# A change to a kernel

A Trainium2 kernel in raw Bass. Each change is traced through the code before it is run; then its result is given, and at the end why.

## The inputs

From the reference program:

~~~python
D_MODEL = 1024
BATCH = 1
SEQ = 512
DEPTH = 1
D_FF = 2816
ROPE_THETA = 10000.0
NORM_EPS = 1e-6
Q_BLOCK = 128
H_A = 8
Q_LORA = 384
KV_LORA = 256
D_NOPE = 64
D_ROPE_A = 32
D_V_A = 64
H_IDX = 8
D_IDX = 32
TOPK_MAX = 256
DIL_PAIRS = ((128, 1), (512, 4), (2048, 16))
N_GROUPS_B = 3
H_B = 4
D_HEAD_B = 64
N_MOD = 9
COLS = (Q_LORA, KV_LORA, D_ROPE_A, D_IDX, H_IDX, 3 * N_GROUPS_B * H_B * D_HEAD_B, 2 * D_MODEL)
D_IN = sum(COLS)
WIDTH_A = H_A * D_V_A
WIDTH_B = H_B * D_HEAD_B
CHUNK = 64
HG_HEADS = 8
HG_DK = 128
HG_DV = D_MODEL // HG_HEADS
HG_KW = HG_HEADS * HG_DK
HG_VW = HG_HEADS * HG_DV
FOX_HEADS = 8
FOX_DH = 128
FOX_W = FOX_HEADS * FOX_DH
MEM_LEN = 256
MEM_HEADS = 4
MEM_DH = D_MODEL // MEM_HEADS
N_BRANCH = 2
EPS = 1e-6
IN_SPLITS = [HG_KW, HG_KW, HG_VW, HG_VW, FOX_W, FOX_W, FOX_W, FOX_HEADS, N_BRANCH * D_MODEL]
IN_COLS = sum(IN_SPLITS)
IN_OFFSETS = list(np.cumsum(IN_SPLITS)[:-1])
_drawn_inputs = setup_inputs
def setup_inputs(seed=0):
    out = dict(first_inputs(seed))
    for name, value in second_inputs(seed + 1).items():
        if name != "x":
            out[name + "_2"] = value
    return out
def setup_inputs(seed=0):
    import zlib
    import numpy as np
    out = dict(_drawn_inputs(seed))
    spreads = {}
    factors = {'g_pre_ffn1': 2.804,
     'g_post_ffn1': 3.782,
     'g_pre_ffn2': 4.129,
     'g_post_ffn2': 5.679,
     'b_gate_2': 8.0,
     'ffn2_pre_g_2': 3.133,
     'ffn2_post_g_2': 4.302}
    for name, (base, spread) in spreads.items():
        noise = np.random.default_rng([zlib.crc32(name.encode()), seed]).standard_normal(out[name].shape)
        drawn = base * np.exp(spread * noise) if base else spread * noise
        out[name] = __import__('jax').numpy.asarray(drawn.astype(out[name].dtype))
    for name, factor in factors.items():
        out[name] = (out[name] * factor).astype(out[name].dtype)
    return out
~~~

## The kernel

This version passes the check below. Parts that the changes do not touch are left out, as marked.

~~~python
import math
from dataclasses import dataclass
import concourse.bass as bass
import numpy as np
from concourse import mybir
F32 = mybir.dt.float32
F32R = mybir.dt.float32r
I32 = mybir.dt.int32
U32 = mybir.dt.uint32
ALU = mybir.AluOpType
ACT = mybir.ActivationFunctionType
AX = mybir.AxisListType
P = 128
S = 512
D = 1024
FF = 2816
DB = D // P
FB = FF // P
TT = S // P
CH = 2048
# ... lines 21 to 28 left out
BY_DVE = 6
# ... lines 30 to 32 left out
H_A, H_IDX, H_B, HG, FOX, MEM_H, MEM = 8, 8, 4, 8, 8, 4, 256
class Signal:
    def __init__(self, nc, name, known):
        self.sem, self.n, self.at, self.known = nc.alloc_semaphore("s_" + name), 0, {}, known
    def of(self, stage):
        return Stage(self, stage)
    def up(self, *key, by=1):
        assert key not in self.at, key
        self.n += by
        self.at[key] = self.n
        return self.sem, by
# ... lines 44 to 48 left out
    def up(self, *key, by=1):
        return self.whole.up(self.stage, *key, by=by)
# ... lines 51 to 94 left out
    at, n = {}, 0
    for name, a in c.items():
        at[name] = n
        n += a.shape[1]
    return np.concatenate([a.astype(f32) for a in c.values()], 1), at
CONSTS, CONST_AT = constants()
def build(nc, io, known):
    pe, act, dve, pool, sp = nc.tensor, nc.scalar, nc.vector, nc.gpsimd, nc.sync
    book = {}
    def signal(name):
        book[name] = Signal(nc, name, known.get(name))
        return book[name]
    def sb(name, shape, dt, kb):
        return nc.alloc_sbuf_tensor_at(name, shape, dt, offset=512 + int(round(kb * 1024)))
# ... lines 109 to 111 left out
    AHI = sb("AHI", [P, DB, S], F32R, 64)
    ALO = sb("ALO", [P, DB, S], F32R, 80)
    ONES = sb("ONES", [P, P], F32, 96)
    IDENT = sb("IDENT", [P, P], F32, 96.5)
# ... lines 116 to 123 left out
    R = 104
    PS = nc.alloc_psum_tensor("PS", [P, 8, S], F32)
# ... lines 126 to 134 left out
    freed, count = {}, {"fed": 0, "taken": 0}
    def feed():
        n = count["fed"]
        if n == n_chunks:
            return
        count["fed"] += 1
        act.wait_ge(loaded[n % SLOTS], 16 * (n // SLOTS + 1))
        act.activation(WHI[:, n % SLOTS], RAW[:, n % SLOTS], ACT.Copy).then_inc(*w_high.up(n))
    def take():
        n = count["taken"]
        count["taken"] += 1
        pe.wait_ge(*w_low(n))
        return n, n % SLOTS
# ... lines 148 to 159 left out
    A = [(AHI[:, k], ALO[:, k]) for k in range(DB)]
    def three(out, slot, cols, x, first, last):
        hi, lo = x
        pe.matmul(out, WHI[:, slot, cols], hi, start=first, stop=False)
        pe.matmul(out, WHI[:, slot, cols], lo, start=False, stop=False)
        return pe.matmul(out, WLO[:, slot, cols], hi, start=False, stop=last)
    def linear(out, slot, at, step, rhs, width=P):
# ... lines 167 to 221 left out
    def residual(r, order, gain, SQ, between=(None, None), then=None, fill=None):
# ... lines 223 to 270 left out
        def on_dve():
# ... lines 272 to 281 left out
            def part(d):
# ... lines 283 to 290 left out
            def add(d):
# ... lines 292 to 323 left out
    MWF, MW = sb("MWF", [P, M_FIRST, D], F32, R), sb("MW", [P, MBLK, D], F32, R + 99)
# ... lines 325 to 342 left out
    def mod_first_weigh(n):
        b0, nb = GROUPS[n]
        part = [MWF[:, b0:b0 + nb, k * P:(k + 1) * P] for k in range(BY_DVE)]
# ... lines 346 to 351 left out
    def mod_weigh(n):
        part = [MW[:, :, k * P:(k + 1) * P] for k in range(DB)]
# ... lines 354 to 430 left out
    g_mm, u_mm, sg, tz, z_sum, z_hi, z_lo = (signal(n) for n in ("g_mm", "u_mm", "sg", "tz", "z_sum", "z_hi", "z_lo"))
# ... lines 432 to 434 left out
    def ffn(k, s, r, gain, before=None, then=None):
# ... lines 436 to 584 left out
    def gated_sum(m, rhs_a, rhs_b, SG, TZ, ZH, ZL, bias, first=None, ready_a=None):
# ... lines 586 to 602 left out
        def on_act():
# ... lines 604 to 606 left out
            for i in range(DB):
                for f in range(2):
                    act.wait_ge(*g_mm(m, i, f))
                    if i:
                        act.wait_ge(*tz(m, i - 1, f))
                    act.activation(SG[:, f], PS[:, f], ACT.Sigmoid, bias=bias(f, i)).then_inc(*sg.up(m, i, f))
                    feed()
                act.wait_ge(*z_sum(m, i))
                act.activation(ZH[:, i], TZ[:, 0], ACT.Copy).then_inc(*z_hi.up(m, i))
        def on_dve():
            if first:
                first[2]()
            for i in range(DB):
                for f in range(2):
                    dve.wait_ge(*sg(m, i, f))
                    dve.wait_ge(*u_mm(m, i, 1 - f))
                    if i and f == 0:
                        dve.wait_ge(*z_lo(m, i - 1))
                    dve.tensor_tensor(TZ[:, f], PS[:, 2 + f], SG[:, f], ALU.mult).then_inc(*tz.up(m, i, f))
                dve.wait_ge(*tz(m, i, 1))
                dve.tensor_tensor(TZ[:, 0], TZ[:, 0], TZ[:, 1], ALU.add).then_inc(*z_sum.up(m, i))
                dve.wait_ge(*z_hi(m, i))
                dve.tensor_tensor(ZL[:, i], TZ[:, 0], ZH[:, i].bitcast(F32), ALU.subtract).then_inc(*z_lo.up(m, i))
# ... lines 630 to 632 left out
    def square_linear(r, rhs, ready, mid=None, pairs=range(4), m=None):
        if m is not None:
            for f in range(2):
                pe.wait_ge(*sg(m, DB - 1, f))
        for c in pairs:
            n, slot = take()
            if c == 0:
                for q, x in enumerate(rhs):
                    pe.wait_ge(*ready(q))
                    for f in range(2):
                        at = q * 2 * P + f * P
                        y = three(PS[:, f], slot, slice(at, at + P), x, q == 0, q == len(rhs) - 1)
                        if q == len(rhs) - 1:
                            y.then_inc(*y_mm.up(r, f))
                freed[n] = y_mm(r, 1)
                continue
            for f in range(2):
                linear(PS[:, 2 * c + f], slot, f * P, 2 * P, rhs).then_inc(*y_mm.up(r, 2 * c + f))
            freed[n] = y_mm(r, 2 * c + 1)
            if c == 1 and mid:
                mid()
# ... lines 654 to 657 left out
    def mixer1():
        CQH, CQL = (sb(n, [P, 3, S], F32R, R + at) for n, at in (("CQH", 0), ("CQL", 6)))
        CKH, CKL = (sb(n, [P, 2, S], F32R, R + at) for n, at in (("CKH", 12), ("CKL", 16)))
        QKB = sb("QKB", [P, 12, S], F32, R + 20)
        VB = sb("VB", [P, 4, 768], F32, R + 44)
# ... lines 663 to 666 left out
        WID = sb("WID", [P, TT, H_IDX], F32, R + 65.5625)
# ... lines 668 to 673 left out
        WORK = sb("WORK", [P, 9 * P], F32, R + 84)
# ... lines 675 to 693 left out
        vb_mm, vb_copy, iq_mm, iq_copy, rot_mm, rot_a, rot_b, rot_out = (signal(n) for n in (
# ... lines 695 to 706 left out
        def rotated(key, bank, w, rhs, n=P):
            pe.matmul(PS[0:n, bank], w, rhs, start=True, stop=True).then_inc(*rot_mm.up(key))
        def rotate(key, x, bank, cos, sin, out, rows=slice(0, P)):
# ... lines 710 to 713 left out
            dve.tensor_tensor(T1[rows, :], x[rows, :], cos[rows, :], ALU.mult).then_inc(*rot_a.up(key))
            dve.tensor_tensor(T2[rows, :], PS[rows, bank], sin[rows, :], ALU.mult).then_inc(*rot_b.up(key))
            dve.wait_ge(*rot_a(key))
            dve.wait_ge(*rot_b(key))
            dve.tensor_tensor(out, T1[rows, :], T2[rows, :], ALU.add).then_inc(*rot_out.up(key))
# ... lines 719 to 726 left out
        def copy_vb(c, r, bank):
            act.wait_ge(*vb_mm(c, r))
            act.activation(VB[:, r, c * 256:(c + 1) * 256], PS[:, bank, 0:256], ACT.Copy).then_inc(*vb_copy.up(c, r))
        def on_pe():
# ... lines 731 to 755 left out
            pe.wait_ge(*vb_copy(0, 0))
            project_vb(0, 2, slot, 5)
            pe.wait_ge(*vb_copy(0, 1))
# ... lines 759 to 773 left out
            pe.wait_ge(*vb_copy(0, 2))
            rotated("ki", 5, ROT_KI, MISC[:, :])
            pe.wait_ge(*vb_copy(0, 3))
# ... lines 777 to 784 left out
            for u, (h, i) in enumerate(INDEXED):
                n, rows = (i + 1) * P, slice(32 * (h % 4), 32 * (h % 4) + 32)
# ... lines 787 to 790 left out
            for j in range(6):
                n, slot = take()
                for f in range(2):
# ... lines 794 to 802 left out
                    linear(PS[:, 4 + b % 4], slot, f * P, 2 * P, A).then_inc(*qkb_mm.up(b))
# ... lines 804 to 815 left out
        def on_act():
            act.wait_ge(*a_lo(1, DB - 1))
            act.dma_start(POSI[:, :], io["positions"]).then_inc(*in_pos.up(by=16))
            for dst, name in ((INV, "inv"), (ROTQ, "rot_q")):
                c = CONST_AT[name]
                act.dma_start(dst[:, :], io["consts"][:, c:c + dst.shape[-1]]).then_inc(*in_pick.up(name, by=16))
            for j, name in enumerate(("rot32", "rot64", "pick_ki", "rot_ki", "pick_kr", "rot_kr")):
                c = CONST_AT[name]
                act.dma_start(PICK[:, j], io["consts"][:, c:c + P]) \
                    .then_inc(*(in_pick.up(by=16) if j == 5 else in_pick.up(name, by=16)))
# ... lines 826 to 832 left out
            act.activation(MISC[:, :], PS[:, 5], ACT.Copy).then_inc(*misc.up())
# ... lines 834 to 845 left out
            for b in range(5):
                hi, d = ((CQH, b) if b < 3 else (CKH, b - 3))
                act.wait_ge(*lora_t(b))
                act.activation(hi[:, d], XT[:, b % 2], ACT.Copy).then_inc(*lora_hi.up(b))
# ... lines 850 to 852 left out
            for f in range(2):
                act.wait_ge(*iq_mm(f))
                act.wait_ge(*lora_lo(4 - f))
                act.activation(XT[:, f], PS[:, f], ACT.Copy).then_inc(*iq_copy.up(f))
# ... lines 857 to 867 left out
            for j in range(6):
                for f in range(2):
                    b = 2 * j + f
                    act.wait_ge(*qkb_mm(b))
                    act.activation(QKB[:, b], PS[:, 4 + b % 4], ACT.Copy).then_inc(*qkb_copy.up(b))
                feed()
        def on_dve():
# ... lines 875 to 878 left out
            for j in range(2):
                dve.tensor_scalar(ANG[:, :], PS[:, 7], INV[:, j:j + 1], None, ALU.mult).then_inc(*angle.up(j))
                dve.wait_ge(*angle(j))
                for n, shift in enumerate((0.0, 0.25)):
# ... lines 883 to 890 left out
                    for c, part in enumerate(TURN):
                        dve.scalar_tensor_tensor(out=REST[:, n], in0=TURNF[:, :], scalar=-part, in1=src,
                                                 op0=ALU.mult, op1=ALU.add).then_inc(*angle.up(j, n, c))
# ... lines 894 to 913 left out
            for b in range(5):
# ... lines 915 to 918 left out
                dve.tensor_tensor(lo[:, d], XT[:, b % 2], hi[:, d].bitcast(F32), ALU.subtract).then_inc(*lora_lo.up(b))
# ... lines 920 to 925 left out
            for u, (h, i) in enumerate(INDEXED):
                n, dst, w = (i + 1) * P, WORK[:, tile_cols(i)], WID[:, i, h:h + 1]
                dve.wait_ge(*isc_relu(u))
                if h == 0:
                    dve.tensor_scalar(dst, RL[:, u % 2, 0:n], w, None, ALU.mult).then_inc(*work.up(u))
                else:
                    dve.wait_ge(*work(u - 3))
                    dve.scalar_tensor_tensor(out=dst, in0=RL[:, u % 2, 0:n], scalar=w, in1=dst,
                                             op0=ALU.mult, op1=ALU.add).then_inc(*work.up(u))
            for i in range(1, TT):
                diag = WORK[:, tile_cols(i)][:, i * P:(i + 1) * P]
                dve.wait_ge(*work(len(INDEXED) - TT + i))
                dve.tensor_tensor(diag, diag, CAUSAL[:, :], ALU.add).then_inc(*top.up(i, "diag"))
# ... lines 939 to 955 left out
            m.then_inc(*kr_set.up())
            for b in range(12):
                dve.wait_ge(*qkb_copy(b))
                rotate(("qkb", b), QKB[:, b], b % 2, COS32, SIN32, QKB[:, b])
        on_pe()
        on_act()
        on_dve()
        VP = [sb("VP", [P, TT, P], F32, R + 75), sb("VP2", [P, TT, P], F32, 102)]
        SM = sb("SM", [P, 2, 10 * P], F32, R + 77)
# ... lines 965 to 970 stand in the diff
        def scores_of(f, i):
            bank, at = ((0, 3 * P), (1, 0), (0, 0), (2, 0))[i]
            return PS[:, 3 * f + bank, at:at + (i + 1) * P]
        def bank_of(i):
            return i or 2
        def heads_on_pe():
            chunks = {}
            def project_q(p, f):
                if f == 0:
                    chunks["heads"] = take()
                n, slot = chunks["heads"]
                if p >= 2:
                    pe.wait_ge(*vb_copy(1 + (p - 2) // 2, p % 2 * 2 + f))
                elif p:
                    pe.wait_ge(*rot_b(("q", 0, f)))
                elif f == 0:
# ... lines 987 to 1011 left out
            def values_b(p):
# ... lines 1013 to 1016 left out
                for f in range(2):
                    if p < NP - 1:
                        pe.wait_ge(*rot_b(("q", p + 1, f)))
                    else:
                        pe.wait_ge(*vb_copy(c, f))
# ... lines 1022 to 1024 left out
            def weigh(p):
                pe.wait_ge(*kr_set())
                pe.wait_ge(*k_copy(p, 1))
                for f in range(2):
# ... lines 1029 to 1033 left out
                    elif f == 0:
                        pe.wait_ge(*oa_lo(p - 1))
# ... lines 1036 to 1076 left out
        def heads_on_act():
            act.preload_act_table_set("exp_and_others")
            def copy_q(p):
                for f in range(2):
# ... lines 1081 to 1085 left out
                    act.activation(XT[0:D_QK, f], PS[0:D_QK, 6 + f], ACT.Copy).then_inc(*q_copy.up(p, f))
            def copy_k(p):
# ... lines 1088 to 1092 left out
                for f in range(2):
                    act.activation(KF[0:NOPE, f], PS[f * NOPE:(f + 1) * NOPE, 6], ACT.Copy).then_inc(*k_copy.up(p, f))
# ... lines 1095 to 1106 left out
            def copy_turned(p, f):
# ... lines 1108 to 1111 left out
                for i in ORDER:
                    act.wait_ge(*turn_mm(p, f, bank_of(i)))
                    act.activation(PT[:, 0:i + 1, i * P:(i + 1) * P],
                                   scores_of(f, i).rearrange("p (j q) -> p j q", q=P), ACT.Copy) \
# ... lines 1116 to 1119 left out
            feed()
            for p in range(NP):
                more = p < NP - 1
# ... lines 1123 to 1127 left out
                if more:
                    copy_k(p + 1)
                copy_turned(p, 1)
                if more:
                    copy_v(p + 1)
                act.wait_ge(*oa_mm(p, 1))
                act.activation(OAH[:, p], PS[:, 0], ACT.Copy).then_inc(*oa_hi.up(p))
                if more:
                    feed()
                for f in range(2):
# ... lines 1138 to 1143 stand in the diff
                    dve.wait_ge(*q_copy(p, f))
                    if p:
                        dve.wait_ge(*at_mm(p - 1, f, ORDER[-1]))
                    rotate(("q", p, f), XT[:, f], 6 + f, COSQ, SINQ, QF[0:D_QK, f], rows=slice(0, D_QK))
            def weigh(p, f):
                st = STAT[:, 32 * f:32 * f + 32]
                if p:
                    dve.wait_ge(*turn_mm(p - 1, f, ORDER[-1]))
                for i in ORDER:
                    n, c = (i + 1) * P, AT[i]
                    dve.wait_ge(*at_mm(p, f, bank_of(i)))
                    dve.memset(st[:, 12 + i:13 + i], 0.0)
                    dve.tensor_tensor_reduce(SM[:, f, c:c + n], scores_of(f, i), SEL[:, c:c + n],
                                             -D_QK ** -0.5, 3e38, ALU.add, ALU.min, st[:, i:i + 1]) \
# ... lines 1158 to 1164 left out
            for i in range(1, TT):
                dve.wait_ge(*sel(i))
            turn_q(0)
            for p in range(NP):
                weigh(p, 0)
                weigh(p, 1)
                dve.wait_ge(*oa_hi(p))
                dve.tensor_tensor(OAL[:, p], PS[:, 0], OAH[:, p].bitcast(F32), ALU.subtract).then_inc(*oa_lo.up(p))
                if p < NP - 1:
                    turn_q(p + 1)
# ... lines 1175 to 1216 stand in the diff
                pe.wait_ge(*ptb_copy(n, 1))
                if hp == 1 and r == 0 and f == 0:
                    pe.wait_ge(*ob_lo(0))
# ... lines 1220 to 1240 stand in the diff
                    st = STAT[:, 32 * u:32 * u + 32]
                    act.wait_ge(*b_low(n, 1))
                    act.activation(SMB[:, u], SMB[:, u], ACT.Exp, bias=st[:, 1:2], scale=-1.0, accum_out=st[:, 2:3]) \
                        .then_inc(*b_exp.up(n))
                if 0 < n <= NU:
                    m, u = n - 1, (n - 1) % 2
# ... lines 1247 to 1260 stand in the diff
                if n < NU:
                    (hp, r, f), u = UNITS[n], n % 2
                    st = STAT[:, 32 * u:32 * u + 32]
# ... lines 1264 to 1274 stand in the diff
                    dve.reciprocal(st[:, 3:4], st[:, 2:3]).then_inc(*b_inv.up(n))
                    dve.wait_ge(*b_inv(n))
                    dve.tensor_scalar(SMB[:, u], SMB[:, u], st[:, 3:4], None, ALU.mult).then_inc(*b_p.up(n))
                if n - 2 in (7, 15):
# ... lines 1279 to 1299 stand in the diff
            return sb(name, shape, dt, R + kb)
        OBH, OBL, OAR = at("OBH2", [P, DB, S], 0, F32R), at("OBL2", [P, DB, S], 16, F32R), at("OAR", [P, HG, S], 32)
        FQ, FK, FV = at("FQ", [P, S], 48), at("FK", [P, S], 50), at("FV", [P, TT, P], 52)
        MASKC, NEGC, PICKH = at("MASKC", [P, 10 * P], 54), at("NEGC", [P, S], 59), at("PICKH", [P, P], 61)
        LEVELS, RESET = at("LEVELS", [P, 8, P], 61.5), at("RESET", [P, S], 65.5)
        XC = [at("XC0", [P, 2, S], 67.5), at("XC1", [P, 2, S], 71.5)]
        SIG = [at("SIG0", [P, 2, S], 75.5), at("SIG1", [P, 2, S], 79.5)]
        XG, FVF, SIGG = at("XG", [P, S], 83.5), at("FVF", [P, S], 83.5), at("SIGG", [P, S], 85.5)
        B, E = at("B", [P, S], 87.5), at("E", [P, 2, S], 89.5)
# ... lines 1309 to 1313 left out
        in_bias, in_levels = signal("in_bias"), signal("in_levels")
        qf_mm, fb_mm, fdec, fdec_act, bound, bound_exp, masks_set = (signal(n) for n in (
            "qf_mm", "fb_mm", "fdec", "fdec_act", "bound", "bound_exp", "masks_set"))
        xc, ig_mm, sig_step, sig, qh, fg, kk, lf, b_scan, ks_sub, ks_exp, ks, dec_exp, qs_exp, qs = (
            signal(n) for n in ("xc", "ig_mm", "sig_step", "sig", "qh", "fg", "kk", "lf", "b_scan", "ks_sub", "ks_exp",
                                "ks", "dec_exp", "qs_exp", "qs"))
        e_sub, e_exp, e_mul, pair_mm, kept = (signal(n) for n in ("e_sub", "e_exp", "e_mul", "pair_mm", "kept"))
        ks_turn, kst, i_copy, xg, i_turn, itm, st_mm, state, gs, o_mm, o_sq, oar, ssqo = (signal(n) for n in (
            "ks_turn", "kst", "i_copy", "xg", "i_turn", "itm", "st_mm", "state", "gs", "o_mm", "o_sq", "oar", "ssqo"))
        fvf_copy, fv_turn, pick = (signal(n) for n in ("fvf_copy", "fv_turn", "pick"))
        fqk_mm, fqk_copy, fv_mm, fv_copy = (x.of("fox") for x in (q_mm, q_copy, v_mm, v_copy))
        hg_sum, hg_ln, hg_rin, to_gain, oa_hi, oa_lo = (x.of("hgrn") for x in (y_sum, y_ln, rin_y, scaled, a_hi, a_lo))
# ... lines 1326 to 1338 left out
        def on_pe():
# ... lines 1340 to 1397 left out
            for f in range(2):
                linear(PS[:, 5 + f], slot, f * P, 2 * P, A).then_inc(*fqk_mm.up(0, f))
            freed[n] = fqk_mm(0, 1)
            n, slot = take()
            linear(PS[:, 3], slot, D, P, A).then_inc(*fb_mm.up())
            linear(PS[:, 7], slot, 0, P, A).then_inc(*fv_mm.up(0))
            freed[n] = fv_mm(0)
            turn_values(0)
            for h in range(HG):
# ... lines 1407 to 1410 left out
                linear(PS[:, 0], slot, 0, 2 * P, A).then_inc(*ig_mm.up(h, 0))
                level(h, 1)
                scores(h)
                if h:
                    pe.wait_ge(*state(h - 1, TT - 2))
# ... lines 1416 to 1421 left out
                linear(PS[:, 1], slot, P, 2 * P, A).then_inc(*ig_mm.up(h, 1))
# ... lines 1423 to 1430 left out
                if more:
                    n, slot = take()
                    linear(PS[:, 0], slot, 0, 2 * P, A).then_inc(*qf_mm.up(h + 1, 0))
# ... lines 1434 to 1439 left out
                if more:
                    pe.wait_ge(*xg(h))
                    linear(PS[:, 1], slot, P, 2 * P, A).then_inc(*qf_mm.up(h + 1, 1))
# ... lines 1443 to 1445 left out
                if more:
                    n, slot = take()
                    pe.wait_ge(*f_pt(h, 2))
                    linear(PS[:, 6], slot, 0, P, A).then_inc(*fv_mm.up(h + 1))
# ... lines 1450 to 1452 left out
                if more:
                    n, slot = take()
                    pe.wait_ge(*xc(h + 1))
                    linear(PS[:, 0], slot, 0, 2 * P, A).then_inc(*fqk_mm.up(h + 1, 0))
# ... lines 1457 to 1470 left out
                pe.wait_ge(*state(h, TT - 2))
# ... lines 1472 to 1478 left out
        def on_act():
            act.wait_ge(*a_lo(4, DB - 1))
            act.dma_start(FBIAS[0:FOX, :], io["fox_bias"]).then_inc(*in_bias.up(by=16))
            for dst, name, ev in ((RESET[:, :], "reset", in_levels.up("reset", by=16)),
                                  (LEVELS[:, :, :].rearrange("p a b -> p (a b)"), "levels", in_levels.up(by=16))):
                c = CONST_AT[name]
                act.dma_start(dst, io["consts"][:, c:c + dst.shape[-1]]).then_inc(*ev)
# ... lines 1486 to 1492 left out
            def gates_of(h):
                act.wait_ge(*xc(h))
                if h >= 2:
                    act.wait_ge(*pair_mm(h - 2, 7))
                sigmoid(("qf", h), SIG[h % 2][:, :, :], XC[h % 2][:, :, :])
# ... lines 1498 to 1500 left out
            def copy_qk(h, f):
# ... lines 1502 to 1504 left out
                act.activation((FQ, FK)[f][:, :], PS[:, f if h else 5 + f], ACT.Copy).then_inc(*fqk_copy.up(h, f))
            def copy_v(h):
# ... lines 1507 to 1510 left out
                act.activation(FVF[:, :], PS[:, 6 if h else 7], ACT.Copy).then_inc(*fvf_copy.up(h))
# ... lines 1512 to 1535 left out
            for h in range(HG):
# ... lines 1537 to 1551 left out
                act.activation(IFM[:, :], PS[:, 0], ACT.Copy).then_inc(*i_copy.up(h))
# ... lines 1553 to 1563 left out
                act.activation(ITM[:, :, :], PS[:, 4].rearrange("p (c t) -> p c t", t=P), ACT.Copy).then_inc(*itm.up(h))
# ... lines 1565 to 1582 left out
                act.activation(OBH[:, h], PS[:, 5], ACT.Copy).then_inc(*fo_hi.up(h))
# ... lines 1584 to 1590 left out
        def on_dve():
# ... lines 1592 to 1597 left out
            def keys(h):
# ... lines 1599 to 1601 left out
                dve.tensor_scalar(x[:, 1], s[:, 1], OML[:, h:h + 1], LB[:, h:h + 1], ALU.mult, ALU.add).then_inc(*fg.up(h))
                dve.wait_ge(*fg(h))
                dve.tensor_scalar(s[:, 1], x[:, 1], -1.0, 1.0, ALU.mult, ALU.add).then_inc(*kk.up(h))
            b4 = B[:, :].rearrange("p (c s) -> p c s", s=P)
            def scan(h):
# ... lines 1607 to 1615 left out
                dve.tensor_tensor(KS[:, :].rearrange("p (c s) -> p c s", s=P),
                                  b4[:, :, P - 1:P].to_broadcast([P, TT, P]), b4, ALU.subtract).then_inc(*ks_sub.up(h))
# ... lines 1618 to 1620 left out
            def level_sub(h, o):
# ... lines 1622 to 1629 left out
                dve.tensor_tensor(e1, b1, anchor, ALU.subtract).then_inc(*e_sub.up(h, o))
# ... lines 1631 to 1654 left out
            def weigh_out(h):
# ... lines 1656 to 1660 left out
                dve.tensor_tensor(SSQ[:, :], SSQ[:, :], SQO[:, :], ALU.add).then_inc(*ssqo.up(h))
# ... lines 1662 to 1682 left out
            dve.tensor_tensor(x_f, low_f, t_f, ALU.subtract).then_inc(*fdec.up("log"))
# ... lines 1684 to 1686 left out
            dve.tensor_tensor_scan(low_f, t_f, x_f, 0.0, ALU.mult, ALU.add).then_inc(*fdec.up("sum"))
            dve.wait_ge(*fdec("sum"))
            dve.tensor_scalar(NEGC[0:FOX, :], low_f, -math.sqrt(P), None, ALU.mult).then_inc(*fdec.up("neg"))
            dve.wait_ge(*bound_exp())
            dve.tensor_scalar(LB[:, :], LB[:, :], 1.0, None, ALU.add).then_inc(*bound.up("one"))
# ... lines 1692 to 1694 left out
            dve.tensor_scalar(OML[:, :], LB[:, :], -1.0, 1.0, ALU.mult, ALU.add).then_inc(*bound.up("oml"))
# ... lines 1696 to 1702 left out
            for h in range(HG):
# ... lines 1704 to 1711 left out
                for i in ORDER:
# ... lines 1713 to 1716 left out
                    dve.tensor_tensor_reduce(SMF[:, c:c + n], scores_of(i, n), MASKC[:, c:c + n], -P ** -0.5, 3e38,
                                             ALU.add, ALU.min, STATF[:, i:i + 1]).then_inc(*f_low.up(h, i))
# ... lines 1719 to 1734 left out
                dve.tensor_copy(STATE[:, 0], PS[:, 3, 0:P]).then_inc(*state.up(h, 0))
                for c in range(1, TT - 1):
                    dve.wait_ge(*state(h, c - 1))
                    dve.scalar_tensor_tensor(out=STATE[:, c], in0=STATE[:, c - 1], scalar=DEC[:, c:c + 1],
                                             in1=PS[:, 3, c * P:(c + 1) * P], op0=ALU.mult, op1=ALU.add) \
                        .then_inc(*state.up(h, c))
# ... lines 1741 to 1751 left out
                dve.tensor_tensor(OBL[:, h], PS[:, 5], OBH[:, h].bitcast(F32), ALU.subtract).then_inc(*fo_lo.up(h))
# ... lines 1753 to 1761 left out
        OAH, OAL = at("OAH2", [P, DB, S], 64, F32R), at("OAL2", [P, DB, S], 80, F32R)
# ... lines 1763 to 1766 left out
        def norm_on_act():
# ... lines 1768 to 1771 left out
            for h in range(HG):
                act.wait_ge(*to_gain(h))
                act.activation(OAH[:, h], TO[:, h % 2], ACT.Copy).then_inc(*oa_hi.up(h))
        def norm_on_dve():
            dve.wait_ge(*hg_rin())
            for h in range(HG + 1):
                if h < HG:
                    if h >= 2:
                        dve.wait_ge(*oa_lo(h - 2))
                    dve.scalar_tensor_tensor(out=TO[:, h % 2], in0=OAR[:, h], scalar=vec("hg_norm_g_2", h, 1),
                                             in1=RIN[:, :], op0=ALU.mult, op1=ALU.mult).then_inc(*to_gain.up(h))
                if h:
                    dve.wait_ge(*oa_hi(h - 1))
                    dve.tensor_tensor(OAL[:, h - 1], TO[:, (h - 1) % 2], OAH[:, h - 1].bitcast(F32), ALU.subtract) \
                        .then_inc(*oa_lo.up(h - 1))
        ZH, ZL = at("ZH2", [P, DB, S], 32, F32R), at("ZL2", [P, DB, S], 48, F32R)
        SG, TZ = at("SG2", [P, 2, S], 96), at("TZ2", [P, 2, S], 100)
# ... lines 1789 to 1794 left out
    def memory(z, then):
# ... lines 1796 to 1816 left out
        def norm_on_act():
# ... lines 1818 to 1826 left out
            for d in range(DB):
                act.wait_ge(*mem_t(d))
                act.activation(MH[:, d], TM[:, d % 2], ACT.Copy).then_inc(*mem_hi.up(d))
        def norm_on_dve():
            dve.wait_ge(*mem_rin())
            for d in range(DB):
# ... lines 1833 to 1835 left out
                dve.tensor_tensor(ML[:, d], TM[:, d % 2], MH[:, d].bitcast(F32), ALU.subtract).then_inc(*mem_lo.up(d))
        act.wait_ge(*z_lo(1, DB - 1))
        act.dma_start(MEMT[:, :, :], io["memT"].rearrange("(k p) n -> p k n", p=P)).then_inc(*in_mem.up(by=16))
# ... lines 1839 to 1912 left out
        def on_act():
            def k(h):
                if h:
                    act.wait_ge(*m_s(h - 1))
                for f in range(2):
                    act.wait_ge(*m_mm("k", h, f))
                    act.activation(MK[:, f], PS[:, 2 + f, 0:MEM], ACT.Copy).then_inc(*m_copy.up("k", h, f))
# ... lines 1920 to 1923 left out
            for h in range(MEM_H):
# ... lines 1925 to 1933 left out
                for j in range(2):
                    act.wait_ge(*m_mm("v", h, j))
                    act.activation(MV[:, j], PS[:, 6 + j, 0:MEM], ACT.Copy).then_inc(*m_copy.up("v", h, j))
# ... lines 1937 to 1939 left out
                for j in range(2):
                    act.wait_ge(*m_turn(h, j))
                    act.activation(PTM[:, j], PS[:, 4 + j], ACT.Copy).then_inc(*m_pt.up(h, j))
                for f in range(2):
                    act.wait_ge(*mo_mm(h, f))
                    act.activation(OMH[:, 2 * h + f], PS[:, 6 + f], ACT.Copy).then_inc(*mo_hi.up(h, f))
# ... lines 1946 to 1991 left out
    ffn(2, 3, 3, coef(6), before=norms[3])
    prenorm(4, lambda d: x_new(3, d), vec("mix_pre_g_2"))
    memory(mixer2(), norms[6])
    ffn(3, 6, 6, coef(7), before=norms[6])
# ... lines 1996 to 1998 left out
    for d in range(DB):
        act.wait_ge(*x_new(6, d))
        act.dma_start(io["out"][d * P:(d + 1) * P, :], X[:, d]).then_inc(s_out, 16)
# ... lines 2002 to 2004 left out
def weight_chunks(w):
    out = []
    def blocks(a, rows=P):
        return a.reshape(-1, P, a.shape[1]).transpose(1, 0, 2).reshape(P, -1)
    def chunk(*parts):
        a = np.concatenate(parts, 1)
        out.append(np.pad(a, ((0, 0), (0, CH - a.shape[1]))))
    def ffn(gate, up, down):
        for i in range(FB // 2):
            chunk(blocks(gate[:, i * 256:(i + 1) * 256]))
            chunk(blocks(up[:, i * 256:(i + 1) * 256]))
        for c in range(FB // 2):
            chunk(blocks(down[c * 256:(c + 1) * 256]))
    def square(a, pairs=None):
        for i in pairs or range(a.shape[1] // 256):
            chunk(blocks(a[:, i * 256:(i + 1) * 256]))
    w1 = {k: v[0] for k, v in w.items()}
    ffn(w1["w_gate1"], w1["w_up1"], w1["w_down1"])
    w_in = np.concatenate([w1["w_in"][:, :712], np.zeros((D, 56), np.float32)], 1)
    for i in range(3):
        chunk(blocks(w_in[:, i * 256:(i + 1) * 256]))
    square(w1["w_in"][:, 2248:2504])
    chunk(blocks(w1["w_iq"].reshape(Q_LORA, -1)))
    square(w1["w_in"][:, 712:2248])
    def heads(i):
        hs = slice(2 * i, 2 * i + 2)
        chunk(blocks(w1["w_uq"][:, hs].reshape(Q_LORA, -1)), blocks(w1["w_uk"][:, hs].reshape(KV_LORA, -1)),
              blocks(w1["w_uv"][:, hs].reshape(KV_LORA, -1)))
    heads(0)
    heads(1)
    square(w1["w_in"][:, 2504:2760])
    heads(2)
    heads(3)
# ... lines 2038 to 2045 stand in the diff
    ffn(w2["ffn1_w_in"][:, :FF], w2["ffn1_w_in"][:, FF:], w2["ffn1_w_down"])
    q_a, f_a, i_a, g_a, q_b, k_b, v_b = (w2["w_in"][:, n * D:(n + 1) * D] for n in range(7))
    f_b, gates = w2["w_in"][:, 7 * D:7 * D + FOX], w2["w_in"][:, 7 * D + FOX:]
    def pair(a, b, h):
        c = slice(h * P, (h + 1) * P)
        chunk(blocks(np.concatenate([a[:, c], b[:, c]], 1)))
    pair(q_a, f_a, 0)
    pair(q_b, k_b, 0)
    chunk(blocks(v_b[:, 0:P]), blocks(np.pad(f_b, ((0, 0), (0, P - FOX)))))
    for h in range(HG):
        pair(i_a, g_a, h)
        if h < HG - 1:
            pair(q_a, f_a, h + 1)
            chunk(blocks(v_b[:, (h + 1) * P:(h + 2) * P]))
            pair(q_b, k_b, h + 1)
    for d in range(DB):
        c = slice(d * P, (d + 1) * P)
        chunk(blocks(gates[:, :D][:, c]), blocks(w2["w_branch_b"][:, c]))
        chunk(blocks(gates[:, D:][:, c]), blocks(w2["w_branch_a"][:, c]))
    square(w2["w_out"])
    for h in range(MEM_H):
        c = slice(h * MEM, (h + 1) * MEM)
        for a in ((w2["w_mkv"][:, :D], w2["w_mq"]) if h == 0 else (w2["w_mq"], w2["w_mkv"][:, :D])) + (w2["w_mkv"][:, D:],):
            chunk(blocks(a[:, c]))
# ... lines 2070 to 2074 left out
def kernel(**inputs):
# ... lines 2076 to 2090 left out
    for _ in range(2):
        nc = _bacc.Bacc("TRN2", target_bir_lowering=False, num_devices=1, dynamic_dma_scratch_size=256)
        io = {n: nc.dram_tensor(f"in_{n}", a.shape, mybir.dt.from_np(a.dtype), kind="ExternalInput").ap()
              for n, a in arrays.items()}
        io["out"] = nc.dram_tensor("out_xT", (D, S), F32, kind="ExternalOutput").ap()
# ... lines 2096 to 2098 left out
~~~

## The check

Each version is built for the chip and then run in the instruction-level simulator with its race detector on. The run must end, and the outputs must be finite and agree with the reference within bounds. A version can fail by a data race, a semaphore race, a deadlock, NaN or inf, wrong values, a read of memory that it has not written, or a refusal by the build. The simulator fills memory that was never written with NaN and refuses most reads of bytes that still belong to an earlier tile.

## Change 1, to the kernel above

~~~diff
--- before.py
+++ after.py
@@ -965,6 +965,8 @@
         PT = sb("PT", [P, TT, S], F32, R + 87)
         OAH, OAL = sb("OAH", [P, 4, S], F32R, R + 103), sb("OAL", [P, 4, S], F32R, R + 111)
         NP = H_A // 2
+        MASKB = sb("MASKB", [P, 9, P], F32, R + 15.5)
+        in_maskb = signal("in_maskb")
         oa_mm, oa_hi, oa_lo = out_mm, out_hi, out_lo
         AT = [0, P, 3 * P, 6 * P]
         ORDER = (0, 2, 1, 3)
@@ -1138,6 +1140,10 @@
                     copy_vb(1 + p // 2, p % 2 * 2 + f, 6 + f)
                 if p % 2:
                     feed()
+                if p == NP - 1:
+                    c = CONST_AT["near0"]
+                    act.dma_start(MASKB[:, :, :], io["consts"][:, c:c + 9 * P].rearrange("p (m k) -> p m k", k=P)) \
+                        .then_inc(*in_maskb.up(by=16))
         def heads_on_dve():
             def turn_q(p):
                 for f in range(2):
@@ -1175,42 +1181,60 @@
         heads_on_pe()
         heads_on_act()
         heads_on_dve()
-        MASKB = sb("MASKB", [P, 9, P], F32, R + 67)
-        SMB = sb("SMB", [P, 2, 6 * P], F32, R + 77)
-        PTB = sb("PTB", [P, 2, 6 * P], F32, R + 87)
+        SMB = sb("SMB", [P, 2, 6 * P], F32, R + 8)
+        PTB = sb("PTB", [P, 2, 6 * P], F32, R + 67)
         OBH, OBL = sb("OBH", [P, 2, S], F32R, R + 0), sb("OBL", [P, 2, S], F32R, R + 4)
-        in_maskb = signal("in_maskb")
+        GA, GB, GC = (sb(n, [P, k, S], F32, R + at) for n, k, at in (("GA", 4, 95), ("GB", 4, 56), ("GC", 8, 73)))
         b_mm, b_low, b_exp, b_inv, b_p, bt_mm, ptb_copy, ob_mm, ob_hi, ob_lo = (x.of("dilated") for x in (
             at_mm, at_low, at_exp, at_inv, at_p, turn_mm, pt_copy, out_mm, out_hi, out_lo))
+        g_copy = signal("g_copy")
         UNITS = [(hp, r, f) for hp in range(2) for r in range(4) for f in range(2)]
         NU = len(UNITS)
+        PARTS = [3] * 14 + [2, 2, 1, 1]
+        def gates_of(i):
+            buf, k = ((GA, i), (GB, i - 2), (GC, i - 4), (GC, i - 4))[i // 2]
+            return buf[:, 2 * k:2 * k + 2]
         def units_on_pe():
+            state = {"part": 0}
+            def gate_part():
+                g, part = divmod(state["part"], 3)
+                state["part"] += 1
+                if g % 2 == 0 and part == 0:
+                    state["n"], state["slot"] = take()
+                n, slot = state["n"], state["slot"]
+                if g >= 2 and part == 0:
+                    pe.wait_ge(*g_copy(g - 2))
+                for q in range(*((0, 3), (3, 6), (6, 8))[part]):
+                    at = q * 2 * P + g % 2 * P
+                    m = three(PS[:, 5 + g % 2], slot, slice(at, at + P), A[q], q == 0, q == DB - 1)
+                if part == 2:
+                    m.then_inc(*g_mm.up(0, g // 2, g % 2))
+                    if g % 2:
+                        freed[n] = g_mm(0, g // 2, 1)
             def scores(n):
                 (hp, r, f), u = UNITS[n], n % 2
                 rows = slice(f * 64, f * 64 + 64)
-                if n >= 2:
-                    pe.wait_ge(*b_low(n - 2, 1))
-                elif n == 0:
+                if n:
+                    pe.wait_ge(*b_low(n - 1, 1))
+                else:
                     pe.wait_ge(*oa_lo(NP - 1))
                 for j in range(4):
-                    m = pe.matmul(PS[:, 2 * u, j * P:(j + 1) * P], QKB[rows, hp, r::4], QKB[rows, 6 + hp, j::4],
+                    m = pe.matmul(PS[:, 0, j * P:(j + 1) * P], QKB[rows, hp, r::4], QKB[rows, 6 + hp, j::4],
                                   start=True, stop=True)
                 for grp in (1, 2):
-                    m = pe.matmul(PS[:, 2 * u + 1, (grp - 1) * P:grp * P], QKB[rows, 2 * grp + hp, r::4],
+                    m = pe.matmul(PS[:, 1, (grp - 1) * P:grp * P], QKB[rows, 2 * grp + hp, r::4],
                                   QKB[rows, 6 + 2 * grp + hp, r::4], start=True, stop=True)
                 m.then_inc(*b_mm.up(n))
             def turned(n):
                 u = n % 2
                 pe.wait_ge(*b_p(n))
-                if n >= 2:
-                    pe.wait_ge(*ptb_copy(n - 2, 0))
+                if n:
+                    pe.wait_ge(*ptb_copy(n - 1, 1))
                 for j in range(4):
-                    m = pe.transpose(PS[:, 4 + u, j * P:(j + 1) * P], SMB[:, u, j * P:(j + 1) * P], IDENT[:, :])
+                    m = pe.transpose(PS[:, 2, j * P:(j + 1) * P], SMB[:, u, j * P:(j + 1) * P], IDENT[:, :])
                 m.then_inc(*bt_mm.up(n, 0))
-                if n >= 1:
-                    pe.wait_ge(*ptb_copy(n - 1, 1))
                 for j in range(2):
-                    m = pe.transpose(PS[:, 6, j * P:(j + 1) * P], SMB[:, u, S + j * P:S + (j + 1) * P], IDENT[:, :])
+                    m = pe.transpose(PS[:, 3, j * P:(j + 1) * P], SMB[:, u, S + j * P:S + (j + 1) * P], IDENT[:, :])
                 m.then_inc(*bt_mm.up(n, 1))
             def values(n):
                 (hp, r, f), u = UNITS[n], n % 2
@@ -1220,21 +1244,26 @@
                 for j in range(6):
                     grp, res = (0, j) if j < 4 else (j - 3, r)
                     c = grp * 256 + (2 * hp + f) * 64
-                    m = pe.matmul(PS[f * 64:f * 64 + 64, 7, r * P:(r + 1) * P], VB[:, res, c:c + 64],
+                    m = pe.matmul(PS[f * 64:f * 64 + 64, 4, r * P:(r + 1) * P], VB[:, res, c:c + 64],
                                   PTB[:, u, j * P:(j + 1) * P], start=j == 0, stop=j == 5)
                 m.then_inc(*ob_mm.up(n))
             for n in range(NU + 2):
+                gate_part()
                 if n < NU:
                     scores(n)
+                if PARTS[n] > 1:
+                    gate_part()
                 if 0 < n <= NU:
                     turned(n - 1)
+                if PARTS[n] > 2:
+                    gate_part()
                 if n > 1:
                     values(n - 2)
         def units_on_act():
-            act.wait_ge(*oa_lo(NP - 1))
-            c = CONST_AT["near0"]
-            act.dma_start(MASKB[:, :, :], io["consts"][:, c:c + 9 * P].rearrange("p (m k) -> p m k", k=P)) \
-                .then_inc(*in_maskb.up(by=16))
+            def keep_gate(g):
+                act.wait_ge(*g_mm(0, g // 2, g % 2))
+                act.activation(gates_of(g // 2)[:, g % 2], PS[:, 5 + g % 2], ACT.Copy).then_inc(*g_copy.up(g))
+            done = 0
             for n in range(NU + 2):
                 if n < NU:
                     u = n % 2
@@ -1247,14 +1276,19 @@
                     act.wait_ge(*bt_mm(m, 0))
                     if m >= 2:
                         act.wait_ge(*ob_mm(m - 2))
-                    act.activation(PTB[:, u, 0:S], PS[:, 4 + u], ACT.Copy).then_inc(*ptb_copy.up(m, 0))
+                    act.activation(PTB[:, u, 0:S], PS[:, 2], ACT.Copy).then_inc(*ptb_copy.up(m, 0))
                     act.wait_ge(*bt_mm(m, 1))
-                    act.activation(PTB[:, u, S:S + 2 * P], PS[:, 6, 0:2 * P], ACT.Copy).then_inc(*ptb_copy.up(m, 1))
+                    act.activation(PTB[:, u, S:S + 2 * P], PS[:, 3, 0:2 * P], ACT.Copy).then_inc(*ptb_copy.up(m, 1))
+                if sum(PARTS[:n + 1]) >= 3 * (done + 1):
+                    keep_gate(done)
+                    done += 1
                 if n - 2 in (7, 15):
                     hp = UNITS[n - 2][0]
                     act.wait_ge(*ob_mm(n - 2))
                     act.activation(OBH[:, hp].rearrange("p (a r) -> p a r", r=4),
-                                   PS[:, 7].rearrange("p (r a) -> p a r", r=4), ACT.Copy).then_inc(*ob_hi.up(hp))
+                                   PS[:, 4].rearrange("p (r a) -> p a r", r=4), ACT.Copy).then_inc(*ob_hi.up(hp))
+                if n % 2 and n < NU:
+                    feed()
         def units_on_dve():
             dve.wait_ge(*in_maskb())
             for n in range(NU + 2):
@@ -1264,11 +1298,11 @@
                     dve.wait_ge(*b_mm(n))
                     if n >= 2:
                         dve.wait_ge(*bt_mm(n - 2, 1))
-                    dve.tensor_tensor_reduce(SMB[:, u, 0:S], PS[:, 2 * u],
+                    dve.tensor_tensor_reduce(SMB[:, u, 0:S], PS[:, 0],
                                              MASKB[:, 3 - r:7 - r].rearrange("p m k -> p (m k)"), -0.125, 3e38,
                                              ALU.add, ALU.min, st[:, 0:1]).then_inc(*b_low.up(n, 0))
                     dve.wait_ge(*b_low(n, 0))
-                    dve.tensor_tensor_reduce(SMB[:, u, S:S + 2 * P], PS[:, 2 * u + 1, 0:2 * P],
+                    dve.tensor_tensor_reduce(SMB[:, u, S:S + 2 * P], PS[:, 1, 0:2 * P],
                                              MASKB[:, 7:9].rearrange("p m k -> p (m k)"), -0.125, st[:, 0:1],
                                              ALU.add, ALU.min, st[:, 1:2]).then_inc(*b_low.up(n, 1))
                     dve.wait_ge(*b_exp(n))
@@ -1279,21 +1313,67 @@
                     hp = UNITS[n - 2][0]
                     dve.wait_ge(*ob_hi(hp))
                     dst = OBL[:, hp].rearrange("p (a r) -> p a r", r=4)
-                    dve.tensor_tensor(dst, PS[:, 7].rearrange("p (r a) -> p a r", r=4),
+                    dve.tensor_tensor(dst, PS[:, 4].rearrange("p (r a) -> p a r", r=4),
                                       OBH[:, hp].rearrange("p (a r) -> p a r", r=4).bitcast(F32), ALU.subtract) \
                         .then_inc(*ob_lo.up(hp))
         units_on_pe()
         units_on_act()
         units_on_dve()
         ZH, ZL = sb("ZH", [P, DB, S], F32R, R + 20), sb("ZL", [P, DB, S], F32R, R + 36)
-        SG, TZ = sb("SG", [P, 2, S], F32, R + 77), sb("TZ", [P, 2, S], F32, R + 81)
+        TZ = sb("TZ", [P, 2, S], F32, R + 52)
         SQ = sb("SQ_mix1", [P, 2, S], F32, R + 88)
-        pe.wait_ge(*ob_lo(1))
-        gated_sum(0, [(OAH[:, k], OAL[:, k]) for k in range(4)], [(OBH[:, k], OBL[:, k]) for k in range(2)],
-                  SG, TZ, ZH, ZL, lambda f, i: 0.0)
+        BRANCHES = ([(OAH[:, k], OAL[:, k]) for k in range(4)], [(OBH[:, k], OBL[:, k]) for k in range(2)])
+        def sum_on_pe():
+            at = 0
+            for i in range(DB):
+                if i >= 2:
+                    pe.wait_ge(*tz(0, i - 2, 1))
+                for f, rhs in enumerate(BRANCHES):
+                    if i == 0 and f:
+                        pe.wait_ge(*ob_lo(1))
+                    for q, x in enumerate(rhs):
+                        if at % 16 == 0:
+                            n, slot = take()
+                        m = three(PS[:, 2 * (i % 2) + f], slot, slice(at % 16 * P, (at % 16 + 1) * P), x,
+                                  q == 0, q == len(rhs) - 1)
+                        at += 1
+                        if at % 16 == 0:
+                            freed[n] = u_mm(0, i, f)
+                    m.then_inc(*u_mm.up(0, i, f))
+        def sum_on_act():
+            act.preload_act_table_set("sigmoid_and_others")
+            def open_gates(i):
+                g = gates_of(i)
+                act.activation(g, g, ACT.Sigmoid).then_inc(*sg.up(0, i))
+            act.wait_ge(*g_copy(2 * DB - 1))
+            open_gates(0)
+            for i in range(DB):
+                if i + 1 < DB:
+                    open_gates(i + 1)
+                act.wait_ge(*z_sum(0, i))
+                act.activation(ZH[:, i], TZ[:, 0], ACT.Copy).then_inc(*z_hi.up(0, i))
+                if i in (1, 3, 6):
+                    feed()
+        def sum_on_dve():
+            for i in range(DB):
+                dve.wait_ge(*sg(0, i))
+                for f in range(2):
+                    dve.wait_ge(*u_mm(0, i, f))
+                    if i and f == 0:
+                        dve.wait_ge(*z_lo(0, i - 1))
+                    dve.tensor_tensor(TZ[:, f], PS[:, 2 * (i % 2) + f], gates_of(i)[:, f], ALU.mult) \
+                        .then_inc(*tz.up(0, i, f))
+                dve.wait_ge(*tz(0, i, 1))
+                dve.tensor_tensor(TZ[:, 0], TZ[:, 0], TZ[:, 1], ALU.add).then_inc(*z_sum.up(0, i))
+                dve.wait_ge(*z_hi(0, i))
+                dve.tensor_tensor(ZL[:, i], TZ[:, 0], ZH[:, i].bitcast(F32), ALU.subtract).then_inc(*z_lo.up(0, i))
+        sum_on_pe()
+        sum_on_act()
+        sum_on_dve()
         act.wait_ge(*z_lo(0, DB - 1))
         act.preload_act_table_set("natural_log_exp_and_others")
-        square_linear(1, [(ZH[:, k], ZL[:, k]) for k in range(DB)], lambda q: z_lo(0, q), m=0)
+        pe.wait_ge(*tz(0, DB - 2, 1))
+        square_linear(1, [(ZH[:, k], ZL[:, k]) for k in range(DB)], lambda q: z_lo(0, q))
         residual(1, list(range(DB)), coef(3), SQ)
     def mixer2():
         def at(name, shape, kb, dt=F32):
@@ -2038,8 +2118,11 @@
     square(w1["w_in"][:, 2760:3016])
     for d in range(DB):
         c = slice(d * P, (d + 1) * P)
-        chunk(blocks(w1["w_in"][:, 3016:4040][:, c]), blocks(w1["w_up_b"][:, c]))
-        chunk(blocks(w1["w_in"][:, 4040:5064][:, c]), blocks(w1["w_up_a"][:, c]))
+        chunk(blocks(np.concatenate([w1["w_in"][:, 3016:4040][:, c], w1["w_in"][:, 4040:5064][:, c]], 1)))
+    ups = [blocks(w1[n][:, d * P:(d + 1) * P]) for d in range(DB) for n in ("w_up_a", "w_up_b")]
+    ups = np.concatenate(ups, 1)
+    for c in range(0, ups.shape[1], CH):
+        chunk(ups[:, c:c + CH])
     square(w1["w_o"])
     ffn(w1["w_gate2"], w1["w_up2"], w1["w_down2"])
     w2 = {k[:-2]: v[0] for k, v in w.items() if k.endswith("_2") and v.ndim == 3}
~~~

### Trace

1. The diff, hunk by hunk.
 - Heads setup: MASKB moves to R+15.5 (4.5 KiB, ending at R+20), and `in_maskb` is created earlier.
 - `heads_on_act`: the MASKB DMA is issued at the end of p = 3.
 - Units setup: SMB R+8..14, PTB R+67..73, OBH/OBL 0..8, GA 95..103, GB 56..64, GC 73..89, signal `g_copy`.
 - `units_on_pe`: `gate_part` on banks 5 and 6; scores on banks 0, 1; turns on 2, 3; values on 4.
 - `units_on_act` / `units_on_dve`: same bank renaming, `keep_gate`, and a feed on odd n.
 - Sum phase: `sum_on_pe/act/dve` replace `gated_sum`, with TZ at R+52..56 and banks 0..3; `square_linear` loses m=0.
 - Weights: 8 paired gate chunks plus packed ups.

2. MASKB against CKH (12..16) and CKL (16..20). Do the K and V projections still read them when the DMA lands? The DMA follows `act.wait_ge(*oa_mm(p, 1))` at p = 3. TensorE matmuls complete in program order, and the projections for p = 3 feed the attention that ends in that signal. ACT issues the DMA after that wait, so these bytes are free. DVE keeps `dve.wait_ge(*in_maskb())` before reading the mask.

3. SMB (8..14) lies over CQL and CKH. DVE writes it first after `b_mm(0)`, which PE raises after all its head matmuls. Ordered. OBH and OBL end at R+8, so SMB does not touch them.

4. Chunk counts. Gates: eight chunks of 8*256 = 2048 columns. Ups: (4+2)*128 = 768 columns for each d, times 8 = 6144 = 3 chunks. PE takes 8 in units (48 parts / 6) and 3 in the sum (48 blocks / 16). ACT feeds on n = 1,3,..,15 (8) and at i = 1, 3, 6 (3). These match. Gate order: the chunk holds the 3016 block in the low 128 of each 256 and the 4040 block in the high; g%2 selects them. The old code paired the first gate with bank 2, fed by `w_up_a`; new f = 0 multiplies the first gate with BRANCHES[0] (OAH). Old chunks held w_up_b beside gate 0, consistent with `u_mm(m, i, 1 - f)`. No value fault.

5. `keep_gate` by hand. PARTS sums to 3 at n = 0 (gate 0), 42 at n = 13 (14 gates), 44 at n = 14 (none), 46 at n = 15 (gate 14), 47 (none), 48 at n = 17 (gate 15). PE at gate g waits `g_copy(g - 2)`, always kept on an earlier ACT trip. No cycle.

6. PSUM banks at the boundary from heads to units. At n = 0 PE runs `gate_part()` (g = 0, part 0, bank 5) before scores(0) waits `oa_lo(3)`. Who last used bank 5? `scores_of(1, 3)` gives 3+2 = 5, last read by ACT's `copy_turned(3, 1)`. The values product for f = 1 needs that PT, so its matmul needs those copies; the exact wait is in left-out lines. ACT's printed order puts the copy before `oa_mm(3,1)`. This is likely closed.

7. Bank 6. Who last used it in heads? At the end of p = 3 ACT runs `copy_vb(1 + p // 2, p % 2 * 2 + f, 6 + f)`: vb_copy(2,2) reads bank 6, vb_copy(2,3) reads bank 7. These stand after `oa_hi.up(p)` in ACT's stream. PE's stream in units is: g0 part 0; scores(0), waiting `oa_lo(3)`; g0 part 1; g0 part 2; then at n = 1 `gate_part()` with g = 1, part = 0, whose `three(PS[:, 5 + g % 2], ...)` writes bank 6 with start set. Which wait orders this write after the copy?
 - `if g >= 2 and part == 0` skips g = 1.
 - `oa_lo(3)` comes from DVE after `oa_hi(3)`, which ACT raised before vb_copy(2,2). It proves nothing about that copy.
 - `b_low(0, 1)` would prove it, through in_maskb, but PE waits for it inside scores(1), after this gate_part.
 - values_b's printed waits at p = 3 are `vb_copy(c, f)` with c = 2, that is (2,0) and (2,1), the copies of p = 2.

8. Could `take()` close it through ACT's feed? g = 1 takes nothing; g = 0 took one chunk. Heads take six chunks T0..T5 (heads0, heads1, vb1, heads2, heads3, vb2) and ACT feeds six times: at the start, at p = 0, 1, 2, and after copy_vb at p = 1, 3. heads2 = T3 must be ready for `copy_k(2)` in p = 1, before that trip's feed. Only two feeds precede it, so T3 is at most the second feed and the lead is at least two chunks. Then gate chunk T6 is fed no later than p = 2's `if more: feed()`, ahead of the copies of p = 3. The feed after copy_vb at p = 3 concerns T7 or later. The take does not order it.

9. The old code wrote bank 6 in turned(0), behind `b_p(0)`, hence behind b_exp on ACT and behind both copies. That protection went with the renaming. The Trainium skill's page "PSUM — Partial Sum Buffer" asks for a semaphore guard per bank × quadrant between TensorE and ScalarE; here nothing printed gives one. Lines 1036 to 1076 of heads_on_pe are left out and could hold a wait on vb_copy(2,2); no printed line does.

10. Remaining places. GA: gate 0 is written after g_mm(0,0,0), past scores(0) and `oa_lo(3)`, after DVE's head work. GB and GC come later still. TZ over VB: DVE waits u_mm(0,0,0), later on PE than values(15). Sum banks: bank 4 is left alone; banks 0..3 were drained before ptb_copy(15,1); reuse waits `tz(0, i - 2, 1)`. Is freed for the second ups chunk sound? Block 32 falls within i = 5, f = 0, so `freed[n] = u_mm(0, 5, 0)`; PE reaches it after tz(0,3,1), which precedes ACT's feed at i = 3. No cycle. square_linear: banks 0, 1 follow tz(0,6,1); banks 2, 3 follow z_lo(7); banks 5, 6 follow g_copy(15), by way of sg. SQ_mix1 (88..92) overlaps the last gate's end (87..89), read before z_lo(7). Ordered.

11. Weighing: the allocations, counts and later handshakes hold. The one open place is PE's first write of gate 1 to bank 6 against ACT's read of the last VB projection in that bank. With usual timing the values may be right, but the race detector should report the unordered pair. The forecast is a data race, unless a left-out wait covers it.

Verdict before the run: it fails with a data race (chance of passing: 24 in 100).

### Result

The version failed with a data race.

~~~text
PsumBankConflict: PSUM bank conflict (core 0): PE WRITE(PS) and the earlier Activation READ(PS) both use PSUM bank 6, partitions 0-31, and nothing orders them: the earlier instruction is Activation instruction #319 and engine PE is only synchronized with Activation instructions through #318.
Prior Instruction I-6350 : ACT Activation wait:S[s_vb_mm]>=11 out=[dt.float32@VB_4079_set+2048:[[3072, 128], [1, 256]]] in=[dt.float32@PS_set+3072:[[4096, 128], [1, 256]], 0, 1, 0] func=ActivationFunctionType.Copy  update:S[s_vb_copy]++1
Current Instruction I-6706 :  PE Matmult out=[dt.float32@PS_set+3072:[[4096, 128], [1, 512]]] in=[dt.float32r@AHI_53_set:[[4096, 128], [1, 512]], dt.float32r@WHI_52_set+4224:[[6144, 128], [1, 128]]] start_tensor_calc=True stop_tensor_calc=False tile_size=(128, 128) tile_position=(0, 0) 
~~~

## Trying a fix

Step 7 found this fault. Activation #319, with s_vb_mm>=11 and PS+3072, is copy_vb(2, 2) reading bank 6; I-6706, with WHI+4224, is gate 1's first matmul. PE knows ACT only through #318. The repair must supply PE's missing wait on that copy before gate 1.

~~~diff
--- before.py
+++ after.py
@@ -1205,4 +1205,6 @@
                 if g >= 2 and part == 0:
                     pe.wait_ge(*g_copy(g - 2))
+                elif g == 1 and part == 0:
+                    pe.wait_ge(*vb_copy(2, 2))
                 for q in range(*((0, 3), (3, 6), (6, 8))[part]):
                     at = q * 2 * P + g % 2 * P
~~~

Gate 1 now starts only after ACT has emptied bank 6. The copy stands in the heads' ACT stream and needs only an earlier PE product, so the wait closes no cycle. It changes no count and no space. Bank 5's reads precede oa_hi(3), and bank 7 is next written after z_lo. The remaining risk is a second fault in the sum phase or at left-out allocations, which the early report could have hidden. Chance of passing: 80 in 100.

The patched version passed the check.

The run confirms that the added wait closes the reported pair and that no second fault appears; the patched version was not run on a chip. It cures the fault: PE waits for the exact copy that last read bank 6, and no more. Gate 1 gives up only a start ahead of that copy, while gate 0 in bank 5 still runs early. The printed code shows no other place to mend. That bank 5's reads precede `oa_hi(3)` does not by itself guard gate 0, whose first part runs before PE waits for `oa_lo(3)`; the wait that does so stands in left-out lines.

## Why change 1 failed

The deciding rule comes from the Trainium skill's page "PSUM — Partial Sum Buffer": a TensorE write and a ScalarE read of one bank and quadrant need a semaphore between them. If they meet on a chip, it raises `PSUM_COLLISION` and the read can return wrong data. Whether the timing makes them meet is not run. Before the change, the wait on `b_p(0)` gave this order.

The trace in hindsight. The trace's forecast of a data race was right. Step 7 decided it, and step 8 rightly ruled out the weight feed as a guard.

Step 7's c = 2 in `values_b` and step 9's reserve about lines 1036 to 1076 rested on left-out lines. The message settles the latter, since no wait there covers the copy. Step 6 left the exact wait for bank 5 open too; that bank drew no report, although gate 0 comes earlier on PE. Step 7's aside that `b_low(0, 1)` would prove the copy through `in_maskb` is not shown, since no printed wait holds ACT's DMA back until the copy has completed; the forecast does not depend on it. The patched version keeps the sum phase of step 10 and passed, so the run named no second fault.

To carry over. When a change moves work into a PSUM bank ahead of an old handshake, name the last access, read or write, that each other engine made to that bank in the previous phase, and find the wait that covers it for every first trip, above all where the guard starts at g >= 2.
